# Decoder layer: three attention branches, gated merge, convolutional gated feed-forward

A Trainium2 kernel in Tile, and a series of changes to it. Each change is traced through the code, then its result is given.

The kernel normalises two 128-row tiles of `x`, transposes them on TensorE into PSUM, and keeps the scaled result as an F32R pair, `h_hi` and `h_lo`. Each weight `Unit` is loaded into a `raw` tile; `hi` writes its F32R copy on ScalarE and `lo` writes the residual on VectorE or GpSimd, so that `mm3` can sum three products per term in one PSUM tile. Projections feed three attention branches, whose outputs are merged through sigmoid gates, added back to `xs`, normalised again and sent through a gated feed-forward with a three-tap convolution. Tile slots are shared by tag within each pool, and a later tile of a tag waits for the last access of the one it replaces. Dependencies follow the order in which the code writes the accesses, and `tc.manual_schedule` blocks fix the written order on the engines they list.

## The inputs

The reference program's inputs, by name, type and shape:

~~~text
x: float32 [1, 256, 1024]
rel_bias: float32 [32, 16]
norm_mix: float32 [1, 1024]
w_in: float32 [1, 1024, 6162]
cmp_pe_k: float32 [1, 32, 64]
cmp_w1_k: float32 [1, 2048, 256]
cmp_w2_k: float32 [1, 256, 64]
cmp_pe_v: float32 [1, 32, 64]
cmp_w1_v: float32 [1, 2048, 256]
cmp_w2_v: float32 [1, 256, 64]
w_branch: float32 [1, 1024, 1024]
w_out: float32 [1, 1024, 1024]
norm_ffn: float32 [1, 1024]
w_up: float32 [1, 1024, 5632]
conv_w: float32 [1, 3, 5632]
conv_b: float32 [1, 5632]
w_down: float32 [1, 2816, 1024]
norm_final: float32 [1024]
~~~

## The kernel

This version passes the check below.

~~~python
import math
from contextlib import ExitStack
import numpy as np
import concourse.bass as bass
import concourse.tile as tile
from concourse import mybir
from concourse._compat import with_exitstack
F32 = mybir.dt.float32
F32R = mybir.dt.float32r
AF = mybir.ActivationFunctionType
ALU = mybir.AluOpType
AX = mybir.AxisListType
P = 128
WARM = 6
S = 256
D = 1024
KC = D // P
DFF = 2816
NFF = DFF // P
NEG = -1e30
EPS = 1e-6
NT = S // P
C_AQ, C_AK, C_AV = 0, 384, 768
C_BQ, C_BKC, C_BVC, C_BKS, C_BVS, C_BKW, C_BVW, C_BG = 1152, 1536, 1664, 1792, 1920, 2048, 2176, 2304
C_CQ, C_CK, C_CV, C_MG = 2322, 2578, 2834, 3090
A_ID, A_GM, A_N = 0, 128, 136
B_SEL, B_MK, B_PE, B_CONV, B_W2, B_N = 0, 96, 160, 192, 368, 624
R_RB, R_OH, R_MK, R_N = 0, 16, 400, 784
def _constants():
    p = np.arange(P)
    sel = np.zeros((P, 96), np.float32)
    sel[p, np.where(p < 64, p % 32, 32 + p % 32 // 16 * 32 + p % 16)] = 1.0
    mk = np.zeros((P, 64), np.float32)
    for t in range(NT):
        pos = t * P + p
        for b in range(16):
            ok = (b < 15) & (b * 16 + 31 <= pos)
            mk[:, t * 32 + b] = np.where(ok, 0.0, NEG)
            mk[:, t * 32 + 16 + b] = ok
    dist = np.arange(384) - 127
    n = np.maximum(dist, 0)
    nf = np.maximum(n, 1).astype(np.float32)
    large = 16 + (np.log(nf / np.float32(16)) / np.float32(math.log(8.0)) * np.float32(16)).astype(np.int32)
    bucket = np.where(n < 16, n, np.minimum(large, 31))
    onehot = (bucket[None, :] == np.arange(32)[:, None]).astype(np.float32)
    mask = np.zeros((32, 384), np.float32)
    for h in range(16):
        ok = dist >= 0
        if h < 2:
            ok = ok & (dist <= 128)
        elif h < 4:
            ok = ok & (dist % 4 == 0)
        elif h < 6:
            ok = ok & (dist % 16 == 0)
        mask[h] = np.where(ok, 0.0, NEG)
    return np.eye(P, dtype=np.float32), sel, mk, onehot, mask
def _unit_list():
    rows = [(0, D)]
    out = [(f"a{i}", "w_in", rows, [(C_AQ + 256 * i, 256)]) for i in range(3)]
    out.append(("kvc", "w_in", rows, [(C_BKC, 256)]))
    out += [(f"v1{i}", "w_in", [(512 * i, 512)], [(C_AV, 384), (C_BVS, 128)]) for i in range(2)]
    heads = [(C_BQ + 64 * h, 64) for h in (0, 3, 1, 4, 2, 5)]
    out.append(("b0", "w_in", rows, heads[:4]))
    out.append(("b1", "w_in", rows, heads[4:] + [(C_BKS, 128)]))
    out += [(f"v2{i}", "w_in", [(512 * i, 512)], [(C_BVW, 146), (C_CV, 256)]) for i in range(2)]
    out.append(("b2", "w_in", rows, [(C_BKW, 128)]))
    out += [(f"c{i}", "w_in", rows, [(C_CQ + 256 * i, 256)]) for i in range(2)]
    mixed = [(0, 384)] + [(384 + 64 * h, 64) for h in (0, 3, 1, 4, 2, 5)] + [(768, 256)]
    for i in range(4):
        out += [(f"g{i}{b}", "w_in", rows, [(C_MG + D * b + 256 * i, 256)]) for b in range(3)]
        out.append((f"br{i}", "w_branch", mixed, [(256 * i, 256)]))
        out.append((f"wo{i}", "w_out", [(256 * i, 256)], [(0, D)]))
    for i in range(NFF // 2):
        out.append((f"fa{i}", "w_up", rows, [(256 * i, 256)]))
        out.append((f"fu{i}", "w_up", rows, [(DFF + 256 * i, 256)]))
        out.append((f"fd{i}", "w_down", [(256 * i, 256)], [(0, D)]))
    return out
def _unit_places():
    at, places = 0, {}
    for name, _, rows, cols in _unit_list():
        k, n = sum(r for _, r in rows) // P, sum(c for _, c in cols)
        places[name] = (at, k, n)
        at += P * k * n
    return places, at
def _laid_out(a):
    places, size = _unit_places()
    wts = np.empty(size, np.float32)
    for name, src, rows, cols in _unit_list():
        at, k, n = places[name]
        w = a[src][0]
        w = np.concatenate([w[r:r + m] for r, m in rows], 0) if len(rows) > 1 else w[rows[0][0]:sum(rows[0])]
        w = np.concatenate([w[:, c:c + m] for c, m in cols], 1)
        wts[at:at + P * k * n] = w.reshape(k, P, n).transpose(1, 0, 2).ravel()
    w1 = np.stack([a["cmp_w1_k"][0].reshape(8, 2, P, 256), a["cmp_w1_v"][0].reshape(8, 2, P, 256)], 1)
    w1 = w1.reshape(8, 4, P, 256).transpose(0, 2, 1, 3)
    eye, sel, mk, onehot, mask = _constants()
    turn = lambda v: v.reshape(-1, P).T
    conv = np.concatenate([a["conv_w"][0], a["conv_b"]], 0)
    w2 = np.stack([a["cmp_w2_k"][0], a["cmp_w2_v"][0]]).reshape(2, 2, P, 64).transpose(2, 0, 1, 3).reshape(P, 256)
    small_a = np.concatenate([eye, turn(a["norm_mix"])], 1)
    small_b = np.concatenate([sel, mk, turn(a["cmp_pe_k"]), turn(a["cmp_pe_v"]),
                              turn(conv), w2], 1)
    table = np.concatenate([a["rel_bias"], onehot, mask], 1)
    return dict(x=a["x"][0], small_a=small_a, small_b=small_b, table=table, w1=w1, wts=wts,
                norms=np.stack([a["norm_ffn"][0], a["norm_final"]]))
@with_exitstack
def decoder_layer(ctx: ExitStack, tc, x, small_a, small_b, table, w1, wts, norms, out):
    nc = tc.nc
    out = out[0]
    places, _ = _unit_places()
    const = ctx.enter_context(tc.tile_pool(name="const", bufs=1))
    act_pool = ctx.enter_context(tc.tile_pool(name="acts", bufs=1))
    wpool = ctx.enter_context(tc.tile_pool(name="wts", bufs=1))
    small = ctx.enter_context(tc.tile_pool(name="small", bufs=4))
    dram = ctx.enter_context(tc.tile_pool(name="dram", bufs=1, space=bass.MemoryType.DRAM))
    psg = ctx.enter_context(tc.tile_pool(name="psg", bufs=2, space=bass.MemoryType.PSUM))
    xs = act_pool.tile([P, NT, D], F32, name="xs")
    sa_ = const.tile([P, A_N], F32, name="small_a")
    for t in range(NT):
        nc.sync.dma_start(xs[:, t, :], x[t * P:(t + 1) * P, :])
    nc.scalar.dma_start(sa_, small_a)
    half = const.tile([P, 1], F32, name="half")
    nc.vector.memset(half, -0.5)
    warm = const.tile([P, 1], F32, name="warm")
    nc.scalar.activation(warm, half, AF.Exp)
    ident, g_mix = sa_[:, A_ID:A_ID + P], sa_[:, A_GM:A_GM + KC]
    UW = 2048
    wpools = [(wpool, 4, 2)]
    turns = [0, 0]
    def next_tile(dtype, name, which):
        names = [w for w in wpools for _ in range(w[which])]
        pool = names[turns[which - 1] % len(names)]
        return pool[0].tile([P, UW], dtype, name=name, bufs=pool[which])
    def raw_tile():
        t = next_tile(F32, "raw", 1)
        turns[0] += 1
        return t
    def square_mean(src, junk, tag):
        ss = small.tile([P, 1], F32, name="ss" + tag)
        nc.scalar.activation(junk, src, AF.Square, scale=D ** -0.5, accum_out=ss)
        return ss
    def rstd_of(sums, tag):
        ms = small.tile([P, 1], F32, name="ms" + tag)
        if len(sums) == 1:
            nc.vector.tensor_scalar_add(ms, sums[0], EPS)
        else:
            nc.vector.tensor_scalar(ms, sums[0], sums[1], EPS, op0=ALU.add, op1=ALU.add)
        r = small.tile([P, 1], F32, name="rs" + tag)
        nc.gpsimd.tensor_tensor(r, ms, half, op=ALU.pow)
        return r
    K_ORDER = [0, 4, 1, 5, 2, 6, 3, 7]
    def turned_norm(t, src, r, g, hi, lo, pools, xn, engines):
        Q = D // 4
        for q, eng in enumerate(engines):
            sl = slice(q * Q, (q + 1) * Q)
            if eng == "v":
                nc.vector.tensor_scalar_mul(xn[:, sl], src[:, sl], r)
            else:
                nc.scalar.activation(xn[:, sl], src[:, sl], AF.Copy, scale=r)
        ps = [p.tile([P, 512], F32, name=n) for p, n in pools]
        for j in range(KC):
            c = K_ORDER[j]
            o = ps[j % len(ps)][:, j // len(ps) * P:(j // len(ps) + 1) * P]
            nc.tensor.transpose(o, xn[:, c * P:(c + 1) * P], ident)
            sl = slice(t * P, (t + 1) * P)
            nc.scalar.activation(hi[:, c, sl], o, AF.Copy, scale=g[:, c:c + 1])
            nc.vector.scalar_tensor_tensor(lo[:, c, sl], o, g[:, c:c + 1], hi[:, c, sl].bitcast(F32),
                                           op0=ALU.mult, op1=ALU.subtract)
    def normed_tiles():
        return [act_pool.tile([P, KC, S], F32R, name="hn_" + w) for w in ("hi", "lo")]
    class Unit:
        def __init__(self, name, cuts=1):
            at, k, n = places[name]
            self.size = k * n
            self.raw = raw_tile()
            self.parts = next_tile(F32R, "whi", 2), next_tile(F32R, "wlo", 2)
            turns[1] += 1
            src = wts[at:at + P * k * n].rearrange("(p n) -> p n", p=P)
            for i in range(cuts):
                sl = slice(k * n * i // cuts, k * n * (i + 1) // cuts)
                nc.sync.dma_start(self.raw[:, sl], src[:, sl])
            self.views = [t[:, :k * n].rearrange("p (k n) -> p k n", k=k) for t in self.parts]
        def hi(self, i, steps):
            sl = slice(self.size * i // steps, self.size * (i + 1) // steps)
            nc.scalar.activation(self.parts[0][:, sl], self.raw[:, sl], AF.Copy)
        def lo(self, i, steps, eng=None):
            sl = slice(self.size * i // steps, self.size * (i + 1) // steps)
            (eng or nc.vector).tensor_sub(self.parts[1][:, sl], self.raw[:, sl], self.parts[0][:, sl].bitcast(F32))
        def split(self, steps, eng):
            for i in range(steps):
                self.hi(i, steps)
                self.lo(i, steps, eng)
            return self.views
    def unit(name, steps=2, eng=None):
        return Unit(name).split(steps, eng)
    def mm3(ps, ah, al, bh, bl, start, stop):
        nc.tensor.matmul(ps, al, bh, start=start, stop=False)
        nc.tensor.matmul(ps, ah, bl, start=False, stop=False)
        nc.tensor.matmul(ps, ah, bh, start=False, stop=stop)
    mix = ctx.enter_context(tc.tile_pool(name="mix", bufs=1))
    o_hi = mix.tile([P, KC, S], F32R, name="o_hi")
    o_lo = mix.tile([P, KC, S], F32R, name="o_lo")
    mixer = ctx.enter_context(ExitStack())
    qkv = mixer.enter_context(tc.tile_pool(name="qkv", bufs=1))
    att = mixer.enter_context(tc.tile_pool(name="att", bufs=1))
    ps_s = mixer.enter_context(tc.tile_pool(name="ps_s", bufs=2, space=bass.MemoryType.PSUM))
    ps_t = mixer.enter_context(tc.tile_pool(name="ps_t", bufs=2, space=bass.MemoryType.PSUM))
    ps_o = mixer.enter_context(tc.tile_pool(name="ps_o", bufs=2, space=bass.MemoryType.PSUM))
    idle = att.tile([P, 384], F32, name="tt", bufs=3)[:, :S]
    nc.gpsimd.memset(idle, 0.0)
    pt = psg.tile([P, 512], F32, name="g")
    def keep_busy(n):
        for _ in range(n):
            nc.tensor.matmul(pt[:, :S], idle[:, :P], idle, start=True, stop=True)
    h_hi, h_lo = normed_tiles()
    xn = [act_pool.tile([P, D], F32, name=f"xn{t}") for t in range(NT)]
    turned = [p.tile([P, 512], F32, name=n).rearrange("p (c q) -> p c q", c=2)
              for p, n in ((ps_t, "t"), (ps_t, "t"), (ps_o, "o"), (ps_o, "o"))]
    xT = [turned[c // 2][:, c % 2, :] for c in range(KC)]
    u_a0 = Unit("a0", cuts=2)
    HALF = [slice(n * 512, (n + 1) * 512) for n in range(2)]
    def turn(t):
        for c in range(KC):
            nc.tensor.transpose(xT[c][:, t * P:(t + 1) * P], xn[t][:, c * P:(c + 1) * P], ident)
    with tc.manual_schedule(engines={mybir.EngineType.Activation, mybir.EngineType.DVE, mybir.EngineType.Pool,
                                     mybir.EngineType.PE}):
        keep_busy(WARM)
        r = rstd_of([square_mean(xs[:, 0, :], xn[0], "m0")], "m0")
        for sl in HALF:
            nc.vector.tensor_scalar_mul(xn[0][:, sl], xs[:, 0, sl], r)
        turn(0)
        keep_busy(2)
        ss = small.tile([P, 1], F32, name="ssv")
        nc.vector.tensor_tensor_reduce(xn[1][:, HALF[1]], xs[:, 1, HALF[1]], xs[:, 1, HALF[1]], op0=ALU.mult, op1=ALU.add,
                                       scale=1.0 / D, scalar=0.0, accum_out=ss)
        r = rstd_of([square_mean(xs[:, 1, HALF[0]], xn[1][:, HALF[0]], "m1"), ss], "m1")
        nc.vector.tensor_scalar_mul(xn[1][:, HALF[0]], xs[:, 1, HALF[0]], r)
        nc.scalar.activation(xn[1][:, HALF[1]], xs[:, 1, HALF[1]], AF.Copy, scale=r)
        turn(1)
        u_a0.hi(0, 2)
        keep_busy(1)
        begun = small.tile([P, 1], F32, name="begun")
        nc.gpsimd.tensor_copy(begun, xn[1][:, 511:512])
        u_a0.lo(0, 2, nc.gpsimd)
        def hi_part(c, eng):
            if eng == "v":
                nc.vector.tensor_scalar_mul(h_hi[:, c, :], xT[c], g_mix[:, c:c + 1])
            else:
                nc.scalar.activation(h_hi[:, c, :], xT[c], AF.Copy, scale=g_mix[:, c:c + 1])
        def lo_part(c):
            nc.vector.scalar_tensor_tensor(h_lo[:, c, :], xT[c], g_mix[:, c:c + 1], h_hi[:, c, :].bitcast(F32),
                                           op0=ALU.mult, op1=ALU.subtract)
        hi_part(0, "v")
        hi_part(1, "v")
        hi_part(2, "a")
        hi_part(3, "v")
        hi_part(4, "a")
        u_a0.hi(1, 2)
        u_a0.lo(1, 2, nc.gpsimd)
        hi_part(5, "v")
        lo_part(0)
        lo_part(1)
        hi_part(6, "a")
        hi_part(7, "a")
        for c in range(2, KC):
            lo_part(c)
    def chunk_T(view, pool=psg):
        ps = pool.tile([P, 512], F32, name="g")[:, :S]
        for i, k in enumerate(K_ORDER):
            mm3(ps, view(0, k), view(1, k), h_hi[:, k, :], h_lo[:, k, :], i == 0, i == KC - 1)
        return ps
    def chunks_hi_first(views, pss):
        for a, b in ((0, h_hi), (0, h_lo), (1, h_hi)):
            for k in range(KC):
                for view, ps in zip(views, pss):
                    nc.tensor.matmul(ps, view(a, k), b[:, k, :], start=(a == 0 and b is h_hi and k == 0),
                                     stop=(a == 1 and k == KC - 1))
    def to_sbuf(ps, name, scale=1.0):
        o = qkv.tile([P, S], F32, name=name)
        nc.scalar.activation(o, ps, AF.Copy, scale=scale)
        return o
    def plain(u, c):
        return lambda part, k: u[part][:, k, c * P:(c + 1) * P]
    def proj_V(unit_name, n, name):
        v = qkv.tile([P, NT, n], F32, name=name)
        pss = [psg.tile([P, 512], F32, name="g") for _ in range(NT)]
        for i in range(2):
            u = unit(f"{unit_name}{i}")
            for t in range(NT):
                for k in range(4):
                    kk = 4 * i + k
                    mm3(pss[t][:, :n], h_hi[:, kk, t * P:(t + 1) * P], h_lo[:, kk, t * P:(t + 1) * P],
                        u[0][:, k, :], u[1][:, k, :], kk == 0, kk == KC - 1)
        for t in range(NT):
            nc.vector.tensor_copy(v[:, t, :], pss[t][:, :n])
        return v
    aT = []
    for i in range(3):
        if i == 0:
            u = u_a0.views
            pss = [p.tile([P, 512], F32, name=n)[:, :S] for p, n in ((psg, "g"), (ps_s, "s"))]
            chunks_hi_first([plain(u, c) for c in range(2)], pss)
        else:
            u = unit(f"a{i}")
            pss = [chunk_T(plain(u, c)) for c in range(2)]
        for c in range(2):
            j = 2 * i + c
            aT.append(to_sbuf(pss[c], f"aT{j}", 0.125 if j < 3 else 1.0))
    T = qkv.tile([P, 16, 256], F32, name="T")
    def spare():
        return att.tile([P, 384], F32, name="tt", bufs=3)
    tb = mix.tile([P, 4, S], F32, name="gl", bufs=4).rearrange("p a b -> p (a b)")[:32, :R_N]
    nc.sync.dma_start(tb, table)
    sb_ = const.tile([P, B_N], F32, name="small_b")
    nc.sync.dma_start(sb_, small_b)
    sel = sb_[:, B_SEL:B_SEL + 96]
    pe = [sb_[:, B_PE + 16 * w:B_PE + 16 * w + 16] for w in range(2)]
    vec_c = sb_[:, B_CONV:B_CONV + 176].rearrange("p (w c) -> p w c", w=4)
    w2 = sb_[:, B_W2:B_W2 + 256].rearrange("p (w c d) -> p w c d", w=2, c=2)
    pt = psg.tile([P, 512], F32, name="g")
    nc.tensor.matmul(pt[:16, :384], tb[:, R_RB:R_RB + 16], tb[:, R_OH:R_OH + 384], start=True, stop=True)
    dm = spare()[:16, :]
    nc.vector.tensor_add(dm, pt[:16, :384], tb[:16, R_MK:R_MK + 384])
    tvd = dram.tile([16, 384], F32, name="tvd")
    nc.gpsimd.dma_start(tvd, dm)
    base = tvd[:, :]
    for h0, h1 in ((0, 6), (6, 16)):
        nc.gpsimd.dma_start(T[:, h0:h1, :], bass.AP(tensor=base.tensor, offset=base.offset + 384 * h0,
                                                  ap=[[1, P], [384, h1 - h0], [1, 256]]))
    def bias(h, j0, j1):
        b = T[:, h, 255 - j0:256 - j0]
        return bass.AP(tensor=b.tensor, offset=b.offset, ap=[list(b.ap[0]), [-1, j1 - j0]])
    u = unit("kvc")
    flat = att.tile([P, 2, 16, 32], F32, name="flat")
    nc.vector.memset(flat, 0.0)
    for w in range(2):
        ps = chunk_T(plain(u, w))
        for kv in range(2):
            for odd in range(2):
                rows = slice(64 * odd, 64 * odd + 64)
                src = ps[64 * kv:64 * kv + 64, odd:odd + 1]
                src = bass.AP(tensor=src.tensor, offset=src.offset, ap=[list(src.ap[0]), [2, 16], [16, 15]])
                nc.vector.tensor_add(flat[rows, w, :, kv * 16:kv * 16 + 15], src,
                                     pe[w][rows, :, None].to_broadcast([64, 16, 15]))
    V1 = proj_V("v1", 512, "V1")
    def scores(q, k):
        pss = [ps_s.tile([P, 512], F32, name="s")[:, :384] for _ in range(2)]
        for q0, k1, o in ((0, P, slice(0, 128)), (P, S, slice(128, 384))):
            for i in range(2):
                rows = slice(64 * i, 64 * i + 64)
                nc.tensor.matmul(pss[i][:, o], q[rows, q0:q0 + P], k[rows, 0:k1], start=True, stop=True)
        return pss
    def add_max(dst, ps, bias, m):
        nc.vector.tensor_tensor_reduce(dst, ps, bias, op0=ALU.add, op1=ALU.max, scale=1.0,
                                       scalar=-3e38, accum_out=m)
    def transposed(blocks):
        ps = ps_t.tile([P, 512], F32, name="t")[:, :384]
        for i, b in enumerate(blocks):
            nc.tensor.transpose(ps[:, i * P:(i + 1) * P], b, ident)
        o = att.tile([P, 384], F32, name="pT", bufs=6)
        nc.scalar.activation(o, ps, AF.Copy)
        return o
    def o_tile():
        return ps_o.tile([P, 512], F32, name="o")[:, :S]
    def pv(po, terms, more=()):
        steps = []
        for pT, v, v0 in terms:
            steps.append([(slice(0, S), v[:, 0, v0[h]:v0[h] + 64], pT[h][:, 0:256]) for h in range(2)])
            steps.append([(slice(P, S), v[:, 1, v0[h]:v0[h] + 64], pT[h][:, 256:384]) for h in range(2)])
        steps += [[(slice(0, S), *m[h]) for h in range(2)] for m in more]
        with tc.manual_schedule(engines={mybir.EngineType.PE}):
            for i, step in enumerate(steps):
                for h in (1, 0):
                    cols, a, b = step[h]
                    nc.tensor.matmul(po[64 * h:64 * h + 64, cols], a, b, start=i == 0, stop=i == len(steps) - 1)
    def put_o(po, c):
        nc.scalar.activation(o_hi[:, c, :], po, AF.Copy)
        nc.vector.tensor_sub(o_lo[:, c, :], po, o_hi[:, c, :].bitcast(F32))
    def softmax(ps, h, gate=None):
        t = spare()
        m = small.tile([P, 2], F32, name="m")
        z = small.tile([P, 2], F32, name="z")
        nm = small.tile([P, 2], F32, name="nm")
        for i, (a, b) in enumerate(((0, 128), (128, 384))):
            add_max(t[:, a:b], ps[:, a:b], bias(h, 0 if i else 128, 256), m[:, i:i + 1])
        nc.vector.tensor_scalar_mul(nm, m, -1.0)
        for i, (a, b) in enumerate(((0, 128), (128, 384))):
            nc.scalar.activation(t[:, a:b], t[:, a:b], AF.Exp, bias=nm[:, i:i + 1],
                                 accum_out=z[:, i:i + 1])
        r = small.tile([P, 2], F32, name="r")
        if gate is not None:
            nc.vector.tensor_mul(z, z, gate)
        nc.vector.reciprocal(r, z)
        for i, (a, b) in enumerate(((0, 128), (128, 384))):
            nc.vector.tensor_scalar_mul(t[:, a:b], t[:, a:b], r[:, i:i + 1])
        return transposed([t[:, 0:128], t[:, 128:256], t[:, 256:384]])
    a_pT = {}
    t0 = [att.tile([P, 3, 128], F32, name="t0", bufs=2) for _ in range(2)]
    t1 = [att.tile([P, 3, 256], F32, name="t1", bufs=2) for _ in range(2)]
    m = [small.tile([P, 6], F32, name="m6") for _ in range(2)]
    for g in range(3):
        for hh, ps in enumerate(scores(aT[g], aT[3 + g])):
            add_max(t0[hh][:, g, :], ps[:, 0:128], bias(2 * g + hh, 128, 256), m[hh][:, g:g + 1])
            add_max(t1[hh][:, g, :], ps[:, 128:384], bias(2 * g + hh, 0, 256), m[hh][:, 3 + g:4 + g])
    for hh in range(2):
        nm = small.tile([P, 2], F32, name="nm")
        z = small.tile([P, 2], F32, name="z")
        r = small.tile([P, 2], F32, name="r")
        nc.vector.tensor_reduce(nm, m[hh].rearrange("p (a b) -> p a b", a=2), axis=AX.X, op=ALU.max)
        nc.vector.tensor_scalar_mul(nm, nm, -1.0)
        for i, tt in enumerate((t0[hh], t1[hh])):
            f = tt.rearrange("p a b -> p (a b)")
            nc.scalar.activation(f, f, AF.Exp, bias=nm[:, i:i + 1], accum_out=z[:, i:i + 1])
        nc.vector.reciprocal(r, z)
        for i, tt in enumerate((t0[hh], t1[hh])):
            f = tt.rearrange("p a b -> p (a b)")
            nc.vector.tensor_scalar_mul(f, f, r[:, i:i + 1])
        for g in range(3):
            a_pT[g, hh] = transposed([t0[hh][:, g, :], t1[hh][:, g, 0:128], t1[hh][:, g, 128:256]])
    for g in range(3):
        po = o_tile()
        pv(po, [([a_pT[g, hh] for hh in range(2)], V1, [(2 * g + hh) * 64 for hh in range(2)])])
        put_o(po, g)
    ph = o_tile()
    def hidden(i):
        wt = mix.tile([P, 4, S], F32, name="gl", bufs=4)
        nc.sync.dma_start(wt, w1[i])
        for grp in range(4):
            nc.tensor.matmul(ph[32 * grp:32 * grp + 32, :], flat[:, grp // 2, 2 * i + grp % 2, :], wt[:, grp, :],
                             start=(i == 0), stop=(i == 7))
    for i in range(4):
        hidden(i)
    u = unit("b0")
    bq = [to_sbuf(chunk_T(plain(u, c)), f"bq{c}", 0.125) for c in range(2)]
    for i in range(4, 8):
        hidden(i)
    u = unit("b1")
    bq.append(to_sbuf(chunk_T(plain(u, 0)), "bq2", 0.125))
    bks = to_sbuf(chunk_T(plain(u, 1)), "bks")
    hid = spare()[:, :256]
    nc.vector.tensor_copy(hid, ph)
    pg = ps_t.tile([P, 512], F32, name="t")
    for c in range(2):
        nc.tensor.matmul(pg[:, c * 96:c * 96 + 96], hid[:, c * P:(c + 1) * P], sel, start=True, stop=True)
    gx = att.tile([P, 192], F32, name="gx")
    nc.vector.tensor_copy(gx, pg[:, :192])
    ga = att.tile([P, 192], F32, name="ga")
    nc.vector.tensor_mul(ga, gx, gx)
    nc.vector.tensor_mul(ga, ga, gx)
    nc.vector.scalar_tensor_tensor(ga, ga, 0.044715, gx, op0=ALU.mult, op1=ALU.add)
    nc.scalar.activation(ga, ga, AF.Tanh, scale=math.sqrt(2.0 / math.pi))
    nc.vector.tensor_scalar_mul(gx, gx, 0.5)
    ge = att.tile([P, 2, 96], F32, name="ge")
    nc.vector.scalar_tensor_tensor(ge.rearrange("p a b -> p (a b)"), ga, 1.0, gx, op0=ALU.add, op1=ALU.mult)
    pk = ps_t.tile([P, 512], F32, name="t")
    for c in range(2):
        nc.tensor.matmul(pk[0:64, 0:32], w2[:, 0, c, :], ge[:, c, 0:32], start=(c == 0), stop=(c == 1))
    kcmp = att.tile([P, 32], F32, name="kcmp")
    nc.vector.memset(kcmp, 0.0)
    for kv in range(2):
        nc.vector.tensor_copy(kcmp[64 * kv:64 * kv + 64, kv * 16:kv * 16 + 16], pk[0:64, kv * 16:kv * 16 + 16])
    pk = ps_t.tile([P, 512], F32, name="t")
    for c in range(2):
        nc.tensor.matmul(pk[0:64, 0:64], ge[:, c, 32:96], w2[:, 1, c, :], start=(c == 0), stop=(c == 1))
    vcmp = att.tile([P, 3, 128], F32, name="vcmp")
    nc.gpsimd.memset(vcmp, 0.0)
    for i in range(3):
        for kv in range(2):
            nc.vector.tensor_copy(vcmp[32 * i:32 * i + 16, i, kv * 64:kv * 64 + 64], pk[32 * kv:32 * kv + 16, 0:64])
    V2 = proj_V("v2", 402, "V2")
    u = unit("b2")
    bkw = to_sbuf(chunk_T(plain(u, 0)), "bkw")
    ge1 = att.tile([P, NT, 18], F32, name="ge1")
    nc.scalar.activation(ge1, V2[:, :, 128:146], AF.Exp, scale=-1.0)
    nc.vector.tensor_scalar_add(ge1, ge1, 1.0)
    gsel = ge1.rearrange("p t (h b) -> p t h b", h=6)
    pcT = att.tile([96, 2, S], F32, name="pcT")
    for t in range(NT):
        ps = ps_s.tile([P, 512], F32, name="s")[:, :96]
        for c in range(3):
            nc.tensor.matmul(ps[:, 32 * c:32 * c + 32], bq[c][:, t * P:(t + 1) * P], kcmp, start=True, stop=True)
        ps = ps.rearrange("p (c kv b) -> p kv c b", c=3, kv=2)
        wide = att.tile([P, 6, 32], F32, name="sc", bufs=2)
        nc.vector.memset(wide, 0.0)
        sc = wide[:, :, 0:16]
        mk = sb_[:, B_MK + 32 * t:B_MK + 16 + 32 * t][:, None, :].to_broadcast([P, 3, 16])
        ok = sb_[:, B_MK + 16 + 32 * t:B_MK + 32 + 32 * t][:, None, :].to_broadcast([P, 6, 16])
        for kv in range(2):
            nc.vector.tensor_add(sc[:, 3 * kv:3 * kv + 3, :], ps[:, kv], mk)
        m = small.tile([P, 6], F32, name="m6")
        nc.vector.tensor_reduce(m, sc[:, :, 0:15], axis=AX.X, op=ALU.max)
        nc.vector.tensor_sub(sc, sc, m[:, :, None].to_broadcast([P, 6, 16]))
        nc.scalar.activation(sc, sc, AF.Exp)
        z = small.tile([P, 6], F32, name="z6")
        nc.vector.tensor_reduce(z, sc[:, :, 0:15], axis=AX.X, op=ALU.add)
        nc.vector.tensor_mul(z, z, gsel[:, t, :, 0])
        nc.vector.reciprocal(z, z)
        nc.vector.tensor_mul(sc, sc, ok)
        nc.vector.tensor_mul(sc, sc, z[:, :, None].to_broadcast([P, 6, 16]))
        pp = ps_t.tile([P, 512], F32, name="t")[:96, :S].rearrange("p (a q) -> p a q", a=2)
        for a in range(2):
            nc.tensor.transpose(pp[:, a, :], wide[:, 3 * a:3 * a + 3, :].rearrange("p h b -> p (h b)"), ident)
        nc.vector.tensor_copy(pcT[:, :, t * P:(t + 1) * P], pp)
    for c in range(3):
        po = o_tile()
        pT = {}
        for w, k in ((1, bks), (2, bkw)):
            for kv, ps in enumerate(scores(bq[c], k)):
                h = c + 3 * kv
                pT[w, kv] = softmax(ps, 6 + h, gsel[:, :, h, w])
        pv(po, [([pT[2, kv] for kv in range(2)], V2, [kv * 64 for kv in range(2)]),
                ([pT[1, kv] for kv in range(2)], V1, [384 + kv * 64 for kv in range(2)])],
           [[(vcmp[0:96, c, kv * 64:kv * 64 + 64], pcT[:, kv, :]) for kv in range(2)]])
        put_o(po, 3 + c)
    cT = []
    for i in range(2):
        u = unit(f"c{i}")
        for c in range(2):
            cT.append(to_sbuf(chunk_T(plain(u, c)), f"cT{2 * i + c}", 0.125 if i == 0 else 1.0))
    for j in range(2):
        po = o_tile()
        pT = [softmax(ps, 12 + 2 * j + hh) for hh, ps in enumerate(scores(cT[j], cT[2 + j]))]
        pv(po, [(pT, V2, [146 + (2 * j + hh) * 64 for hh in range(2)])])
        put_o(po, 6 + j)
    def gates(i, pool):
        gl = [pool.tile([P, 4, S], F32, name="gl", bufs=4)[:, 0:3, :] for _ in range(2)]
        for b in range(3):
            u = unit(f"g{i}{b}")
            for c in range(2):
                nc.scalar.activation(gl[c][:, b, :], chunk_T(plain(u, c)), AF.Copy)
        return gl
    gl = {i: gates(i, mix) for i in range(2)}
    mixer.close()
    psg2 = ctx.enter_context(tc.tile_pool(name="psg2", bufs=2, space=bass.MemoryType.PSUM))
    psa = ctx.enter_context(tc.tile_pool(name="psa", bufs=1, space=bass.MemoryType.PSUM))
    pools = [psg, psg2]
    turn = [0]
    def gtile():
        turn[0] ^= 1
        return pools[turn[0]].tile([P, 512], F32, name="g")[:, :S]
    late = ctx.enter_context(tc.tile_pool(name="late", bufs=1))
    def norm_weights(i):
        g = late.tile([P, D], F32, name="g")
        nc.sync.dma_start(g, norms[i:i + 1, :].to_broadcast([P, D]))
        return g
    g_ffn = norm_weights(0)
    wpools.append((ctx.enter_context(tc.tile_pool(name="wts2", bufs=1)), 1, 3))
    merge = ctx.enter_context(ExitStack())
    mpool = merge.enter_context(tc.tile_pool(name="mrg", bufs=2))
    def sums():
        return [[psa.tile([P, 512], F32, name=f"acc{t}{n}") for n in range(2)] for t in range(NT)]
    waiting = []
    def later(acc, ah, al, w, c, start, stop, depth):
        def emit(t, n):
            mm3(acc[t][n], ah[:, t * P:(t + 1) * P], al[:, t * P:(t + 1) * P],
                w[0][:, c, n * 512:(n + 1) * 512], w[1][:, c, n * 512:(n + 1) * 512], start, stop)
        waiting.append(emit)
        while len(waiting) > depth:
            e = waiting.pop(0)
            for t in range(NT):
                for n in range(2):
                    e(t, n)
    def flush(t):
        for n in range(2):
            for e in waiting:
                e(t, n)
        if t == NT - 1:
            waiting.clear()
    branch_k = ((0, 3), (3, 6), (6, 8))
    acc = sums()
    for i in range(4):
        if i not in gl:
            gl[i] = gates(i, mix)
        u = unit(f"br{i}", eng=nc.gpsimd if i == 1 else None)
        uo = unit(f"wo{i}")
        if i == 3:
            first = {name: unit(name) for name in ("fa0",)}
        for c in range(2):
            dc = 2 * i + c
            sg = gl[i][c]
            nc.scalar.activation(sg, sg, AF.Sigmoid)
            mg = mpool.tile([P, S], F32, name="mg")
            tmp = mpool.tile([P, S], F32, name="tmp")
            for b, (k0, k1) in enumerate(branch_k):
                ps = gtile()
                for k in range(k0, k1):
                    mm3(ps, u[0][:, k, c * P:(c + 1) * P], u[1][:, k, c * P:(c + 1) * P],
                        o_hi[:, k, :], o_lo[:, k, :], k == k0, k == k1 - 1)
                if b == 0:
                    nc.vector.tensor_mul(mg, ps, sg[:, b, :])
                else:
                    nc.vector.tensor_mul(tmp, ps, sg[:, b, :])
                    nc.vector.tensor_add(mg, mg, tmp)
            mh = mpool.tile([P, S], F32R, name="mh", bufs=4)
            ml = mpool.tile([P, S], F32R, name="ml", bufs=4)
            nc.scalar.activation(mh, mg, AF.Copy)
            nc.vector.tensor_sub(ml, mg, mh.bitcast(F32))
            later(acc, mh, ml, uo, c, dc == 0, dc == KC - 1, 1 if dc < 6 else 2)
    def add_back(t, junk, tag):
        parts = []
        for n in range(2):
            sl = slice(n * 512, (n + 1) * 512)
            nc.vector.tensor_add(xs[:, t, sl], acc[t][n], xs[:, t, sl])
            parts.append(square_mean(xs[:, t, sl], junk[:, sl], f"{tag}{t}{n}"))
        return rstd_of(parts, f"{tag}{t}")
    h_hi, h_lo = normed_tiles()
    xn = [act_pool.tile([P, D], F32, name=f"xn{t}") for t in range(NT)]
    def add(t, n):
        nc.vector.tensor_add(xs[:, t, HALF[n]], acc[t][n], xs[:, t, HALF[n]])
    def square(t, n):
        return square_mean(xs[:, t, HALF[n]], xn[t][:, HALF[n]], f"f{t}{n}")
    def scale(t, r, n):
        for sl in HALF[n:n + 1]:
            nc.vector.scalar_tensor_tensor(xn[t][:, sl], xs[:, t, sl], r, g_ffn[:, sl], op0=ALU.mult, op1=ALU.mult)
    def turned(t, n):
        pool, name = ((psg, "g"), (psg2, "g"), (psa, "acc00"), (psa, "acc01"))[2 * t + n]
        ps = pool.tile([P, 512], F32, name=name).rearrange("p (c q) -> p c q", c=4)
        for c in range(4):
            nc.tensor.transpose(ps[:, c, :], xn[t][:, (4 * n + c) * P:(4 * n + c + 1) * P], ident)
        return ps
    def turn_hi(t, n, ps):
        nc.scalar.activation(h_hi[:, 4 * n:4 * n + 4, t * P:(t + 1) * P], ps, AF.Copy)
    def turn_lo(t, n, ps):
        hi = h_hi[:, 4 * n:4 * n + 4, t * P:(t + 1) * P]
        nc.vector.tensor_sub(h_lo[:, 4 * n:4 * n + 4, t * P:(t + 1) * P], ps, hi.bitcast(F32))
    fu = dict(first)
    with tc.manual_schedule(engines={mybir.EngineType.Activation, mybir.EngineType.DVE, mybir.EngineType.Pool}):
        flush(0)
        flush(1)
        add(0, 0)
        s00 = square(0, 0)
        add(0, 1)
        s01 = square(0, 1)
        add(1, 0)
        s10 = square(1, 0)
        r = rstd_of([s00, s01], "f0")
        add(1, 1)
        s11 = square(1, 1)
        ps = psa.tile([P, 512], F32, name="acc10")
        for _ in range(4):
            nc.tensor.matmul(ps[:, :P], ident, ident, start=True, stop=True)
        scale(0, r, 0)
        tp = [turned(0, 0)]
        r1 = rstd_of([s10, s11], "f1")
        scale(0, r, 1)
        tp.append(turned(0, 1))
        for n in range(2):
            turn_hi(0, n, tp[n])
        scale(1, r1, 0)
        scale(1, r1, 1)
        tp += [turned(1, n) for n in range(2)]
        for n in range(2):
            turn_lo(0, n, tp[n])
            turn_hi(1, n, tp[2 + n])
        for n in range(2):
            turn_lo(1, n, tp[2 + n])
        for name in ("fu0", "fd0"):
            fu[name] = unit(name)
    merge.close()
    mpool = ctx.enter_context(tc.tile_pool(name="ffn", bufs=2))
    acc = sums()
    def conv(ps, ch):
        y = mpool.tile([P, S], F32, name="cy", bufs=3)
        nc.scalar.activation(y, ps, AF.Identity, bias=vec_c[:, 3, ch:ch + 1], scale=vec_c[:, 2, ch:ch + 1])
        for w, sh in ((1, 1), (0, 2)):
            nc.vector.scalar_tensor_tensor(y[:, sh:], ps[:, :S - sh], vec_c[:, w, ch:ch + 1], y[:, sh:],
                                           op0=ALU.mult, op1=ALU.add)
        return y
    for i in range(NFF // 2):
        ua, uu, ud = (fu.pop(f"f{w}{i}", None) or unit(f"f{w}{i}", 4 if i == 1 and w != "d" else 2) for w in "aud")
        for c in range(2):
            ch = 2 * i + c
            def up(u):
                ps = gtile()
                for k in range(KC):
                    mm3(ps, u[0][:, k, c * P:(c + 1) * P], u[1][:, k, c * P:(c + 1) * P],
                        h_hi[:, k, :], h_lo[:, k, :], k == 0, k == KC - 1)
                return ps
            if ch == 0:
                firsts = [gtile() for _ in range(2)]
                chunks_hi_first([plain(ua, j) for j in range(2)], firsts)
            a = conv(firsts[ch] if ch < 2 else up(ua), ch)
            sa = mpool.tile([P, S], F32, name="sa")
            nc.scalar.activation(sa, a, AF.Silu)
            b = conv(up(uu), NFF + ch)
            nc.vector.tensor_mul(sa, sa, b)
            fh = mpool.tile([P, S], F32R, name="fh", bufs=4)
            fl = mpool.tile([P, S], F32R, name="fl", bufs=4)
            nc.scalar.activation(fh, sa, AF.Copy)
            nc.vector.tensor_sub(fl, sa, fh.bitcast(F32))
            later(acc, fh, fl, ud, c, ch == 0, ch == NFF - 1, 1 if ch < NFF - 3 else 3)
    gfin = norm_weights(1)
    y = raw_tile().rearrange("p (t d) -> p t d", t=NT)
    for t in range(NT):
        flush(t)
        r = add_back(t, y[:, t, :], "z")
        for n in range(2):
            sl = slice(n * 512, (n + 1) * 512)
            nc.vector.tensor_mul(y[:, t, sl], xs[:, t, sl], gfin[:, sl])
        for n in range(2):
            sl = slice(n * 512, (n + 1) * 512)
            if n == 0:
                nc.vector.tensor_scalar_mul(y[:, t, sl], y[:, t, sl], r)
            else:
                nc.scalar.activation(y[:, t, sl], y[:, t, sl], AF.Copy, scale=r)
            nc.sync.dma_start(out[t * P:(t + 1) * P, sl], y[:, t, sl])
_OUTS = [((1, 256, 1024), 'float32')]
def kernel(**inputs):
    import concourse.bacc as _bacc
    from concourse.bass_utils import run_bass_kernel_spmd as _run
    nc = _bacc.Bacc("TRN2", target_bir_lowering=False, num_devices=1)
    given = {n: np.ascontiguousarray(a) for n, a in _laid_out(inputs).items()}
    arrays, args = {}, []
    for name, a in given.items():
        arrays[f"in_{name}_dram"] = a
        args.append(nc.dram_tensor(f"in_{name}_dram", a.shape, mybir.dt.from_np(a.dtype), kind="ExternalInput").ap())
    for i, (shape, dtype) in enumerate(_OUTS):
        dt = mybir.dt.from_np(np.dtype(dtype))
        args.append(nc.dram_tensor(f"out_{i}_dram", shape, dt, kind="ExternalOutput").ap())
    with tile.TileContext(nc) as tc:
        decoder_layer(tc, *args)
    r = _run(nc, [arrays], core_ids=[0])
    got = tuple(r.results[0][f"out_{i}_dram"] for i in range(len(_OUTS)))
    return got[0]
~~~

## The check

Each version is built for the chip and then run in the instruction-level simulator with its race detector on. The run must end, and the outputs must be finite and agree with the reference within bounds. A version can fail by a data race (a PSUM bank conflict among them), a semaphore race, a deadlock, NaN or inf, wrong values, a read of memory that it has not written, or a refusal by the build. The simulator fills memory that was never written with NaN and refuses most reads of bytes that still belong to an earlier tile. Tile gives a tile its slot at its first write; tiles of one tag take their slots in the order in which the code first writes them, while other ready work may be reordered; a deadlock over slots is found when the kernel is built.

## Change 1, to the kernel above

~~~diff
--- before.py
+++ after.py
@@ -114,15 +114,15 @@
     small = ctx.enter_context(tc.tile_pool(name="small", bufs=4))
     dram = ctx.enter_context(tc.tile_pool(name="dram", bufs=1, space=bass.MemoryType.DRAM))
     psg = ctx.enter_context(tc.tile_pool(name="psg", bufs=2, space=bass.MemoryType.PSUM))
-    xs = act_pool.tile([P, NT, D], F32, name="xs")
-    sa_ = const.tile([P, A_N], F32, name="small_a")
-    for t in range(NT):
-        nc.sync.dma_start(xs[:, t, :], x[t * P:(t + 1) * P, :])
-    nc.scalar.dma_start(sa_, small_a)
     half = const.tile([P, 1], F32, name="half")
     nc.vector.memset(half, -0.5)
     warm = const.tile([P, 1], F32, name="warm")
     nc.scalar.activation(warm, half, AF.Exp)
+    xs = act_pool.tile([P, NT, D], F32, name="xs")
+    sa_ = const.tile([P, A_N], F32, name="small_a")
+    nc.sync.dma_start(xs[:, 0, :], x[0:P, :])
+    nc.sync.dma_start(sa_, small_a)
+    nc.sync.dma_start(xs[:, 1, :], x[P:S, :])
     ident, g_mix = sa_[:, A_ID:A_ID + P], sa_[:, A_GM:A_GM + KC]
     UW = 2048
     wpools = [(wpool, 4, 2)]
@@ -209,61 +209,30 @@
     idle = att.tile([P, 384], F32, name="tt", bufs=3)[:, :S]
     nc.gpsimd.memset(idle, 0.0)
     pt = psg.tile([P, 512], F32, name="g")
-    def keep_busy(n):
-        for _ in range(n):
-            nc.tensor.matmul(pt[:, :S], idle[:, :P], idle, start=True, stop=True)
+    for i in range(WARM):
+        nc.tensor.matmul(pt[:, :S], idle[:, :P], idle, start=True, stop=True)
     h_hi, h_lo = normed_tiles()
     xn = [act_pool.tile([P, D], F32, name=f"xn{t}") for t in range(NT)]
-    turned = [p.tile([P, 512], F32, name=n).rearrange("p (c q) -> p c q", c=2)
-              for p, n in ((ps_t, "t"), (ps_t, "t"), (ps_o, "o"), (ps_o, "o"))]
-    xT = [turned[c // 2][:, c % 2, :] for c in range(KC)]
+    ps8 = [p.tile([P, 512], F32, name=n)[:, :S] for _ in range(2)
+           for p, n in ((psg, "g"), (ps_s, "s"), (ps_t, "t"), (ps_o, "o"))]
     u_a0 = Unit("a0", cuts=2)
-    HALF = [slice(n * 512, (n + 1) * 512) for n in range(2)]
-    def turn(t):
+    with tc.manual_schedule(engines={mybir.EngineType.Activation, mybir.EngineType.DVE, mybir.EngineType.Pool}):
+        for t in range(NT):
+            r = rstd_of([square_mean(xs[:, t, :], xn[t], f"m{t}")], f"m{t}")
+            for i in range(2):
+                sl = slice(i * 512, (i + 1) * 512)
+                nc.vector.tensor_scalar_mul(xn[t][:, sl], xs[:, t, sl], r)
+            for c in range(KC):
+                nc.tensor.transpose(ps8[c][:, t * P:(t + 1) * P], xn[t][:, c * P:(c + 1) * P], ident)
+        u_a0.hi(0, 2)
+        nc.vector.tensor_copy(u_a0.parts[0][:, 1024:2048], u_a0.raw[:, 1024:2048])
         for c in range(KC):
-            nc.tensor.transpose(xT[c][:, t * P:(t + 1) * P], xn[t][:, c * P:(c + 1) * P], ident)
-    with tc.manual_schedule(engines={mybir.EngineType.Activation, mybir.EngineType.DVE, mybir.EngineType.Pool,
-                                     mybir.EngineType.PE}):
-        keep_busy(WARM)
-        r = rstd_of([square_mean(xs[:, 0, :], xn[0], "m0")], "m0")
-        for sl in HALF:
-            nc.vector.tensor_scalar_mul(xn[0][:, sl], xs[:, 0, sl], r)
-        turn(0)
-        keep_busy(2)
-        ss = small.tile([P, 1], F32, name="ssv")
-        nc.vector.tensor_tensor_reduce(xn[1][:, HALF[1]], xs[:, 1, HALF[1]], xs[:, 1, HALF[1]], op0=ALU.mult, op1=ALU.add,
-                                       scale=1.0 / D, scalar=0.0, accum_out=ss)
-        r = rstd_of([square_mean(xs[:, 1, HALF[0]], xn[1][:, HALF[0]], "m1"), ss], "m1")
-        nc.vector.tensor_scalar_mul(xn[1][:, HALF[0]], xs[:, 1, HALF[0]], r)
-        nc.scalar.activation(xn[1][:, HALF[1]], xs[:, 1, HALF[1]], AF.Copy, scale=r)
-        turn(1)
-        u_a0.hi(0, 2)
-        keep_busy(1)
-        begun = small.tile([P, 1], F32, name="begun")
-        nc.gpsimd.tensor_copy(begun, xn[1][:, 511:512])
-        u_a0.lo(0, 2, nc.gpsimd)
-        def hi_part(c, eng):
-            if eng == "v":
-                nc.vector.tensor_scalar_mul(h_hi[:, c, :], xT[c], g_mix[:, c:c + 1])
-            else:
-                nc.scalar.activation(h_hi[:, c, :], xT[c], AF.Copy, scale=g_mix[:, c:c + 1])
-        def lo_part(c):
-            nc.vector.scalar_tensor_tensor(h_lo[:, c, :], xT[c], g_mix[:, c:c + 1], h_hi[:, c, :].bitcast(F32),
+            nc.scalar.activation(h_hi[:, c, :], ps8[c], AF.Copy, scale=g_mix[:, c:c + 1])
+        for i in range(2):
+            u_a0.lo(i, 2, nc.gpsimd)
+        for c in range(KC):
+            nc.vector.scalar_tensor_tensor(h_lo[:, c, :], ps8[c], g_mix[:, c:c + 1], h_hi[:, c, :].bitcast(F32),
                                            op0=ALU.mult, op1=ALU.subtract)
-        hi_part(0, "v")
-        hi_part(1, "v")
-        hi_part(2, "a")
-        hi_part(3, "v")
-        hi_part(4, "a")
-        u_a0.hi(1, 2)
-        u_a0.lo(1, 2, nc.gpsimd)
-        hi_part(5, "v")
-        lo_part(0)
-        lo_part(1)
-        hi_part(6, "a")
-        hi_part(7, "a")
-        for c in range(2, KC):
-            lo_part(c)
     def chunk_T(view, pool=psg):
         ps = pool.tile([P, 512], F32, name="g")[:, :S]
         for i, k in enumerate(K_ORDER):
@@ -271,8 +240,8 @@
         return ps
     def chunks_hi_first(views, pss):
         for a, b in ((0, h_hi), (0, h_lo), (1, h_hi)):
-            for k in range(KC):
-                for view, ps in zip(views, pss):
+            for view, ps in zip(views, pss):
+                for k in range(KC):
                     nc.tensor.matmul(ps, view(a, k), b[:, k, :], start=(a == 0 and b is h_hi and k == 0),
                                      stop=(a == 1 and k == KC - 1))
     def to_sbuf(ps, name, scale=1.0):
@@ -605,6 +574,7 @@
         return rstd_of(parts, f"{tag}{t}")
     h_hi, h_lo = normed_tiles()
     xn = [act_pool.tile([P, D], F32, name=f"xn{t}") for t in range(NT)]
+    HALF = [slice(n * 512, (n + 1) * 512) for n in range(2)]
     def add(t, n):
         nc.vector.tensor_add(xs[:, t, HALF[n]], acc[t][n], xs[:, t, HALF[n]])
     def square(t, n):
~~~

The change reorders the opening loads, rewrites the first norm around eight `ps8` tiles from four PSUM pools, splits `u_a0` differently, and swaps the loops in `chunks_hi_first`. Two things are to be checked: whether each second tile of a tag in `ps8` gets a slot, given that `pt` holds one of `psg`, and whether both halves of `u_a0.parts[0]` are written before `u_a0.lo` reads them.

`psg`, `ps_s`, `ps_t` and `ps_o` have two slots each, 8 PSUM banks. In `ps8`, tiles 1 and 5 take both "s" slots, 2 and 6 both "t" slots, 3 and 7 both "o" slots. Tag "g" is first written by `pt`, then `ps8[0]`, then `ps8[4]`. The accesses of `pt` are the six `WARM` matmuls, which wait only for the memset of `idle`. After the sixth, `pt`'s slot passes to `ps8[4]`. The first `pss` tiles wait for the `h_lo` reads of `ps8[0]` and `ps8[1]`, which need transposes and ScalarE copies and no `pss` matmul, so no circle closes.

`u_a0.hi(0, 2)` writes `parts[0]` at 0:1024 on ScalarE, and `nc.vector.tensor_copy(u_a0.parts[0][:, 1024:2048], u_a0.raw[:, 1024:2048])` writes the rest on VectorE. Both stand above the loop of `u_a0.lo(i, 2, nc.gpsimd)`, so each Pool read waits for its writer.

The loads fill `xs` as rows 0:128 and 128:256. The swapped loops keep each `ps` at 24 matmuls in unchanged order, and `HALF` is defined before `add` uses it.

Verdict: it passes the check.

Result: the version passed the check.

## Change 2, to the kernel above

~~~diff
--- before.py
+++ after.py
@@ -114,15 +114,15 @@
     small = ctx.enter_context(tc.tile_pool(name="small", bufs=4))
     dram = ctx.enter_context(tc.tile_pool(name="dram", bufs=1, space=bass.MemoryType.DRAM))
     psg = ctx.enter_context(tc.tile_pool(name="psg", bufs=2, space=bass.MemoryType.PSUM))
-    xs = act_pool.tile([P, NT, D], F32, name="xs")
-    sa_ = const.tile([P, A_N], F32, name="small_a")
-    for t in range(NT):
-        nc.sync.dma_start(xs[:, t, :], x[t * P:(t + 1) * P, :])
-    nc.scalar.dma_start(sa_, small_a)
     half = const.tile([P, 1], F32, name="half")
     nc.vector.memset(half, -0.5)
     warm = const.tile([P, 1], F32, name="warm")
     nc.scalar.activation(warm, half, AF.Exp)
+    xs = act_pool.tile([P, NT, D], F32, name="xs")
+    sa_ = const.tile([P, A_N], F32, name="small_a")
+    nc.sync.dma_start(xs[:, 0, :], x[0:P, :])
+    nc.sync.dma_start(sa_, small_a)
+    nc.sync.dma_start(xs[:, 1, :], x[P:S, :])
     ident, g_mix = sa_[:, A_ID:A_ID + P], sa_[:, A_GM:A_GM + KC]
     UW = 2048
     wpools = [(wpool, 4, 2)]
@@ -271,8 +271,8 @@
         return ps
     def chunks_hi_first(views, pss):
         for a, b in ((0, h_hi), (0, h_lo), (1, h_hi)):
-            for k in range(KC):
-                for view, ps in zip(views, pss):
+            for view, ps in zip(views, pss):
+                for k in range(KC):
                     nc.tensor.matmul(ps, view(a, k), b[:, k, :], start=(a == 0 and b is h_hi and k == 0),
                                      stop=(a == 1 and k == KC - 1))
     def to_sbuf(ps, name, scale=1.0):
@@ -605,6 +605,7 @@
         return rstd_of(parts, f"{tag}{t}")
     h_hi, h_lo = normed_tiles()
     xn = [act_pool.tile([P, D], F32, name=f"xn{t}") for t in range(NT)]
+    HALF = [slice(n * 512, (n + 1) * 512) for n in range(2)]
     def add(t, n):
         nc.vector.tensor_add(xs[:, t, HALF[n]], acc[t][n], xs[:, t, HALF[n]])
     def square(t, n):
~~~

The change issues the `xs` and `small_a` loads after the warm-up activation and all on the sync queue, makes the view loop outermost over `k` in `chunks_hi_first`, and defines `HALF` a second time. Two things are to be checked: whether each `ps` in `chunks_hi_first` still starts once and accumulates all its terms, and whether the reordered loads fill all of `xs` and `sa_` before their readers.

For one `ps`, the three (a, b) pairs and eight values of `k` give 24 matmuls. `start` is true where a is 0, b is `h_hi` and k is 0, which is that tile's first matmul; the other 23 add to it. With the view loop outside `k`, each `ps` still receives its terms in the same sequence. The Trainium skill's PSUM page says that a starting matmul clears the written bits of its whole 2 KiB bank. The first call's tiles come from `psg` and `ps_s`, and `firsts` alternates between `psg2` and `psg`, so view 1's start touches another bank than view 0's sums.

The three loads write `xs[:, 0, :]` from rows 0:128, all of `sa_`, and `xs[:, 1, :]` from rows 128:256; with `NT` equal to 2 that is every element. They stand above the slicing of `ident` and `g_mix`, and above `square_mean`, `turn` and `hi_part`, so each reader waits for its load. `warm` reads `half`, which the memset has written.

The second `HALF` has the same two slices as the first.

Verdict: it passes the check.

Result: the version passed the check.

## Change 3, to the kernel above

~~~diff
--- before.py
+++ after.py
@@ -123,6 +123,11 @@
     nc.vector.memset(half, -0.5)
     warm = const.tile([P, 1], F32, name="warm")
     nc.scalar.activation(warm, half, AF.Exp)
+    xs = act_pool.tile([P, NT, D], F32, name="xs")
+    sa_ = const.tile([P, A_N], F32, name="small_a")
+    nc.sync.dma_start(xs[:, 0, :], x[0:P, :])
+    nc.sync.dma_start(sa_, small_a)
+    nc.sync.dma_start(xs[:, 1, :], x[P:S, :])
     ident, g_mix = sa_[:, A_ID:A_ID + P], sa_[:, A_GM:A_GM + KC]
     UW = 2048
     wpools = [(wpool, 4, 2)]
@@ -241,7 +246,8 @@
         keep_busy(1)
         begun = small.tile([P, 1], F32, name="begun")
         nc.gpsimd.tensor_copy(begun, xn[1][:, 511:512])
-        u_a0.lo(0, 2, nc.gpsimd)
+        for i in range(2):
+            u_a0.lo(i, 2, nc.gpsimd)
         def hi_part(c, eng):
             if eng == "v":
                 nc.vector.tensor_scalar_mul(h_hi[:, c, :], xT[c], g_mix[:, c:c + 1])
@@ -256,7 +262,6 @@
         hi_part(3, "v")
         hi_part(4, "a")
         u_a0.hi(1, 2)
-        u_a0.lo(1, 2, nc.gpsimd)
         hi_part(5, "v")
         lo_part(0)
         lo_part(1)
~~~

The change allocates and loads `xs` and `sa_` again after the warm-up activation, and moves the Pool's second `u_a0.lo` ahead of `u_a0.hi(1, 2)`. Two things are to be checked: whether the first `xs` and `small_a` tiles free their single slots for the second ones, and whether the second half of `u_a0.parts[0]` is written before `u_a0.lo(1, 2, nc.gpsimd)` reads it.

The pools `act_pool` and `const` have one slot per tag, and both "xs" tiles and both "small_a" tiles share theirs. The first `xs` is accessed by its two loading DMAs, the first `sa_` by one; the names are then rebound, so every later reader uses the second tiles. Once those three DMAs complete, the slots pass on, and the new loads wait for nothing that depends on them. The second loads again fill both row tiles and `sa_`, so this place holds.

`u_a0.hi(0, 2)` writes `parts[0]` at 0:1024 of 2048 columns. After `begun`, the loop's second trip makes the Pool read `raw` and `parts[0]` at 1024:2048. The writer of that half of `parts[0]` is `u_a0.hi(1, 2)`, written after `hi_part(4, "a")`, below the loop.

Accesses are ordered as written, so `u_a0.hi(1, 2)` must wait for the Pool's read, which comes first. The tile is the first `whi` in its slot, and those columns are unwritten. A chip would suffer too: `parts[1]` at 1024:2048 would keep a residual against stale bytes.

Verdict: it reads memory that it has not written, or goes out of bounds.

Result: the version read memory that it had not written, or went out of bounds.

~~~text
RuntimeError: Attempt to read data for sbuf tensor whi_118 (id: 20) accessed memory that's uninitialized
~~~
